# A change to a kernel

A Trainium2 kernel in Tile for eight cores. Each change is traced through the code before it is run; then its result is given, and at the end why.

## The reference

~~~python
import jax, jax.numpy as jnp
from jax import lax
import numpy as np
D_MODEL = 2048
BATCH = 1
SEQ = 512
DEPTH = 1
D_MIX = D_MODEL
WIDTH_A = D_MIX // 2
WIDTH_B = D_MIX - WIDTH_A
CHUNK = 128
HEADS_A = 8
DH_A = WIDTH_A // HEADS_A
HEADS_B = 16
DH_B = WIDTH_B // HEADS_B
Q_BLOCK = 128
EPS = 1e-6
SPLIT_SIZES = (WIDTH_A, WIDTH_A, WIDTH_A, WIDTH_B, WIDTH_B, WIDTH_B, WIDTH_B, HEADS_B)
D_IN = sum(SPLIT_SIZES)
kernel_name = "hybrid_gmlp_forgetting_attn_block"
def _split_points(sizes):
    pts, acc = [], 0
    for s in sizes[:-1]:
        acc += s
        pts.append(acc)
    return pts
def rms_norm(x, g):
    xf = x.astype(jnp.float32)
    y = xf * lax.rsqrt(jnp.mean(xf * xf, axis=-1, keepdims=True) + EPS)
    return (y * g.astype(jnp.float32)).astype(x.dtype)
def layer_norm(x, g, b):
    xf = x.astype(jnp.float32)
    mu = jnp.mean(xf, axis=-1, keepdims=True)
    xc = xf - mu
    var = jnp.mean(xc * xc, axis=-1, keepdims=True)
    y = xc * lax.rsqrt(var + EPS) * g.astype(jnp.float32) + b.astype(jnp.float32)
    return y.astype(x.dtype)
def chunked_spatial_gating(u, v, ln_g, ln_b, w_s, b_s):
    bsz, s, _ = v.shape
    n = s // CHUNK
    v = layer_norm(v, ln_g, ln_b)
    vc = v.reshape(bsz, n, CHUNK, HEADS_A, DH_A)
    causal = jnp.tril(jnp.ones((CHUNK, CHUNK), dtype=bool))
    w = jnp.where(causal[None], w_s, jnp.zeros_like(w_s))
    mixed = jnp.einsum('hts,bnshd->bnthd', w, vc) + b_s.T[None, None, :, :, None]
    return u * mixed.reshape(bsz, s, WIDTH_A)
def forgetting_attention(q, k, v, f_logit, b_f):
    bsz, s, _ = q.shape
    nb = s // Q_BLOCK
    to_heads = lambda t: t.reshape(bsz, s, HEADS_B, DH_B).transpose(0, 2, 1, 3)
    q, k, v = to_heads(q), to_heads(k), to_heads(v)
    log_f = jax.nn.log_sigmoid(f_logit.astype(jnp.float32) + b_f.astype(jnp.float32))
    F = jnp.cumsum(log_f, axis=1).transpose(0, 2, 1)
    qb = q.reshape(bsz, HEADS_B, nb, Q_BLOCK, DH_B).transpose(2, 0, 1, 3, 4)
    Fb = F.reshape(bsz, HEADS_B, nb, Q_BLOCK).transpose(2, 0, 1, 3)
    k_pos = jnp.arange(s)
    scale = DH_B ** -0.5
    def block(args):
        qi, Fi, i = args
        q_pos = i * Q_BLOCK + jnp.arange(Q_BLOCK)
        logits = jnp.einsum('bhqd,bhkd->bhqk', qi, k).astype(jnp.float32) * scale
        logits = logits + (Fi[..., :, None] - F[..., None, :])
        logits = jnp.where(q_pos[:, None] >= k_pos[None, :], logits, -jnp.inf)
        p = jax.nn.softmax(logits, axis=-1)
        return jnp.einsum('bhqk,bhkd->bhqd', p.astype(v.dtype), v)
    out = lax.map(block, (qb, Fb, jnp.arange(nb)))
    return out.transpose(1, 0, 3, 2, 4).reshape(bsz, s, WIDTH_B)
def setup_float32(seed: int = 0) -> dict:
    key = jax.random.key(0)
    ks = jax.random.split(key, 16)
    f32 = jnp.float32
    nrm = lambda k, shape: jax.random.normal(k, shape, dtype=f32)
    row_scale = (1.0 / jnp.sqrt(jnp.arange(1, CHUNK + 1, dtype=f32)))[None, None, :, None]
    b_f = jnp.linspace(1.0, 5.0, HEADS_B, dtype=f32)[None, :] + 0.1 * nrm(ks[11], (DEPTH, HEADS_B))
    return {
        "x": nrm(ks[0], (BATCH, SEQ, D_MODEL)),
        "c": nrm(ks[1], (BATCH, D_MODEL)),
        "norm_g": 1.0 + 0.1 * nrm(ks[2], (DEPTH, D_MODEL)),
        "w_ada": nrm(ks[3], (DEPTH, D_MODEL, 3 * D_MODEL)) * D_MODEL ** -0.5,
        "b_ada": 0.01 * nrm(ks[4], (DEPTH, 3 * D_MODEL)),
        "w_in": nrm(ks[5], (DEPTH, D_MODEL, D_IN)) * D_MODEL ** -0.5,
        "ln_v_g": 1.0 + 0.1 * nrm(ks[6], (DEPTH, WIDTH_A)),
        "ln_v_b": 0.01 * nrm(ks[7], (DEPTH, WIDTH_A)),
        "w_s": nrm(ks[8], (DEPTH, HEADS_A, CHUNK, CHUNK)) * row_scale,
        "b_s": 1.0 + 0.1 * nrm(ks[9], (DEPTH, HEADS_A, CHUNK)),
        "b_f": b_f,
        "w_out": nrm(ks[10], (DEPTH, D_MIX, D_MODEL)) * D_MIX ** -0.5,
        "final_g": 1.0 + 0.1 * nrm(ks[12], (D_MODEL,)),
    }
def reference_float32(x, c, norm_g, w_ada, b_ada, w_in, ln_v_g, ln_v_b, w_s, b_s, b_f, w_out, final_g):
    cond = jax.nn.silu(c)
    pts = _split_points(SPLIT_SIZES)
    for l in range(DEPTH):
        mod = cond @ w_ada[l] + b_ada[l]
        shift, scale, gate = jnp.split(mod, 3, axis=-1)
        h = rms_norm(x, norm_g[l]) * (1.0 + scale[:, None, :]) + shift[:, None, :]
        z = h @ w_in[l]
        u_a, v_a, g_a, q_b, k_b, v_b, g_b, f_b = jnp.split(z, pts, axis=-1)
        y_a = chunked_spatial_gating(jax.nn.gelu(u_a, approximate=False),
                                     jax.nn.gelu(v_a, approximate=False),
                                     ln_v_g[l], ln_v_b[l], w_s[l], b_s[l]) * jax.nn.silu(g_a)
        y_b = forgetting_attention(q_b, k_b, v_b, f_b, b_f[l]) * jax.nn.silu(g_b)
        y = jnp.concatenate([y_a, y_b], axis=-1) @ w_out[l]
        x = x + gate[:, None, :] * y
    return rms_norm(x, final_g)
_drawn_inputs = setup_float32
def setup_float32(seed=0):
    import zlib
    import numpy as np
    out = dict(_drawn_inputs(seed))
    spreads = {}
    factors = {'b_ada': 4.974, 'ln_v_b': 8.0}
    for name, (base, spread) in spreads.items():
        noise = np.random.default_rng([zlib.crc32(name.encode()), seed]).standard_normal(out[name].shape)
        drawn = base * np.exp(spread * noise) if base else spread * noise
        out[name] = __import__('jax').numpy.asarray(drawn.astype(out[name].dtype))
    for name, factor in factors.items():
        out[name] = (out[name] * factor).astype(out[name].dtype)
    return out
def setup_inputs():
    return {k: jnp.asarray(v).astype(jnp.bfloat16) for k, v in setup_float32(0).items()}
def reference(**inputs):
    out = reference_float32(**{k: v.astype(jnp.float32) for k, v in inputs.items()})
    return jax.tree.map(lambda v: v.astype(jnp.bfloat16), out)
~~~

## The kernel

This version passes the check below.

~~~python
from contextlib import ExitStack
from concourse import mybir
import concourse.bass as bass
from concourse.kernels.custom_comms.operand import DstId, remote_transfer
from concourse.kernels.custom_comms.subchip_allgather import plan
from concourse.libnrt import PhysicalAddress
bf = mybir.dt.bfloat16
f32 = mybir.dt.float32
i32 = mybir.dt.int32
ACT = mybir.ActivationFunctionType
ALU = mybir.AluOpType
AX = mybir.AxisListType
ET = mybir.EngineType
PS = bass.MemoryType.PSUM
EPS = 1e-6
NEG = -1.0e30
def input_shard_spec():
    r = ("core_a", "core_b", "hbm")
    return {
        "c": (None, r),
        "w_ada": (None, r, None),
        "ln_v_g": (None, r),
        "ln_v_b": (None, r),
        "w_s": (None, r, None, None),
        "b_s": (None, r, None),
        "b_f": (None, r),
        "w_out": (None, None, r),
        "final_g": (r,),
    }
def kernel(tc, ins, outs):
    nc = tc.nc
    x, c, w_ada, b_ada, w_in = ins["x"], ins["c"], ins["w_ada"], ins["b_ada"], ins["w_in"]
    out = outs[0]
    V, S, T, G, D = nc.vector, nc.scalar, nc.tensor, nc.gpsimd, nc.sync
    dep = lambda a, b: tc.add_manual_dep(
        a.ins, b.ins.name, mybir.DependencyInfo(mybir.DependencyClass.Sync, mybir.DependencyReason.DATA), reason="order")
    with ExitStack() as es:
        sb = es.enter_context(tc.tile_pool(name="sb", bufs=1))
        rot = es.enter_context(tc.tile_pool(name="rot", bufs=2))
        rot3 = es.enter_context(tc.tile_pool(name="rot3", bufs=4))
        pz = es.enter_context(tc.tile_pool(name="pz", bufs=4, space=PS))
        pq = es.enter_context(tc.tile_pool(name="pq", bufs=2, space=PS))
        pt = es.enter_context(tc.tile_pool(name="pt", bufs=1, space=PS))
        pm = es.enter_context(tc.tile_pool(name="pm", bufs=1, space=PS))
        def t(shape, dt, name):
            return sb.tile(shape, dt, name=name)
        modr = t([128, 9, 32], f32, "modr")
        xq = [t([128, 4, 8, 64], bf, f"xq{q}") for q in range(4)]
        x1r = t([128, 2, 4, 2, 68], bf, "x1r")
        R01 = t([128, 2, 2, 256], bf, "R01")
        R2 = t([128, 2, 256], bf, "R2")
        R3 = t([128, 2, 256], bf, "R3")
        str_ = t([128, 8, 8], f32, "statr")
        gr = t([128, 8, 2], f32, "gater")
        yr = [t([128, 8, 2, 128], bf, f"yr{i}") for i in range(4)]
        fr = [t([128, 8, 129], f32, f"fr{i}") for i in range(3)]
        fr3 = [t([128, 8, 65], f32, f"frh{i}") for i in range(2)]
        ident = t([128, 128], bf, "ident")
        G.memset(ident[:], 0.0)
        G.affine_select(out=ident[:], in_=ident[:], compare_op=ALU.not_equal, fill=1.0, base=0,
                        pattern=[[-1, 128]], channel_multiplier=1)
        eps = t([128, 1], f32, "eps")
        G.memset(eps[:], EPS)
        ones = t([128, 128], f32, "ones")
        G.memset(ones[:], 1.0)
        triu = t([128, 128], f32, "triu")
        G.affine_select(out=triu[:], in_=ones[:], compare_op=ALU.is_ge, fill=0.0, base=0,
                        pattern=[[1, 128]], channel_multiplier=-1)
        mneg = t([128, 128], bf, "mneg")
        G.memset(mneg[:], 0.0)
        G.affine_select(out=mneg[:], in_=mneg[:], compare_op=ALU.is_ge, fill=NEG, base=0,
                        pattern=[[-1, 128]], channel_multiplier=1)
        idf = t([128, 128], f32, "idf")
        G.tensor_copy(out=idf[:], in_=ident[:])
        qa, ka = x1r[:, 0], x1r[:, 1]
        zx1 = t([128, 2, 4, 2, 68], bf, "zx1")
        G.memset(zx1[:], 8.0)
        scr = t([128, 4], f32, "scr")
        dummy = t([128, 512], bf, "dummy")
        G.memset(dummy[:], 0.0)
        es.enter_context(nc.allow_low_precision(reason="bf16 data path"))
        cc = es.enter_context(tc.collective(
            replica_groups=[list(range(8))],
            shared_outs=[modr[:, 0:8]] + [b[:] for b in (*xq, x1r, R01, R2, R3, str_, gr, *yr, *fr, *fr3)],
            sems=20))
        sems = list(cc.sems)
        def bcast(o, i, **kw):
            s = sems.pop(0)
            n = cc.remote_dma_broadcast_einops(o, i, remote_sem=s, **kw)
            trig = cc.last_trigger
            cc.wait_inc(s, n, acquire=[o])
            return trig
        def pairx(o, i):
            s = sems.pop(0)
            for arm in tc.SwitchCoreId([ET.Pool], n=128):
                me = plan(2, arm.node_id_4 & 1)[arm.pa.phys]
                tr_ = []
                for d, w in enumerate(me.writes):
                    pa = PhysicalAddress.from_phys(w.dst)
                    tr_.append(remote_transfer(dst_ids=[DstId(rid=pa.rid, pnc=pa.pnc)], dma_engine_mask=w.engines,
                                               remote_sem=s.sem, src=i[:, d], dst=o[:, me.rank]))
                cc.remote_dma_fused(tr_)
            cc.wait_inc(s, 16, acquire=[o])
        es.enter_context(tc.manual_schedule(engines={ET.PE, ET.Activation, ET.DVE, ET.SP}))
        chain = []
        def load(o, i, gate=4):
            d = D.dma_start(out=o, in_=i)
            if len(chain) >= gate:
                dep(d, chain[-gate])
            chain.append(d)
            return d
        pid = D.partition_id()
        xown = t([64, 2048], bf, "xown")
        D.dma_start(out=xown[:], in_=x[0, bass.ds(pid * 64, 64), :])
        cc2 = t([128, 2], bf, "cc2")
        pack = t([64, 128], bf, "pack")
        wada = [t([128, 2, 2, 1024], bf, f"wada{s}") for s in range(2)]
        wadg = t([128, 2, 2048], bf, "wadg")
        ada_src = w_ada[0, :, 0:4096].rearrange("(k p) (g h c) -> p h k g c", p=128, g=2, h=2)
        S.dma_start(out=wada[0][:, 0, 0], in_=ada_src[:, 0, 0, 0])
        S.dma_start(out=cc2[:], in_=c[0, :].rearrange("(k p) -> p k", p=128))
        S.dma_start(out=wada[0][:, 0, 1], in_=ada_src[:, 0, 0, 1])
        S.activation(out=scr[:, 0:1], in_=eps[:], func=ACT.Gelu)
        load(wada[0][:, 1], ada_src[:, 0, 1])
        D.dma_start(out=pack[0:48, :], in_=b_ada[0, :].rearrange("(k p) -> k p", p=128))
        D.dma_start(out=pack[48:64, :], in_=ins["norm_g"][0, :].rearrange("(k p) -> k p", p=128))
        bsT = t([128, 1], bf, "bsT")
        lng = t([128, 128], bf, "lng")
        lnb = t([128, 128], bf, "lnb")
        bfb = t([128, 2], bf, "bfb")
        wsn = t([128, 128], bf, "wsn")
        fgb = t([128, 256], bf, "fgb")
        w1 = t([128, 16, 386], bf, "w1")
        w2 = t([128, 16, 512], bf, "w2")
        par = pid % 2
        wr = w_in[0].rearrange("(k p) c -> p k c", p=128)
        fsrc = w_in[0, :, bass.ds(pid * 2 + 7168, 2)].rearrange("(k p) c -> p k c", p=128)
        o1 = pid * 128 + par * 896 + 3072
        o2 = pid * 128 + par * 1920
        o3 = pid * 128 + par * 896 + 5120
        ova = pid * 128 + 1024
        def ld1(k, n, flip=False):
            ps_ = [(256, 128, ova), (0, 256, o1)]
            for d, w, o in (ps_[::-1] if flip else ps_):
                load(w1[:, k:k + n, d:d + w], wr[:, k:k + n, bass.ds(o, w)])
        def ld2(k, n):
            for d, o in ((0, o2), (256, o3)):
                load(w2[:, k:k + n, d:d + 256], wr[:, k:k + n, bass.ds(o, 256)])
        load(wada[1][:, 0], ada_src[:, 1, 0])
        load(wada[1][:, 1], ada_src[:, 1, 1])
        ld1(0, 4)
        load(w1[:, :, 384:386], fsrc)
        la = chain[-2]
        D.dma_start(out=bfb[:], in_=ins["b_f"][0, :].unsqueeze(0).to_broadcast([128, 2]))
        lb = []
        ld1(4, 4)
        lb.append(chain[-1])
        ld1(8, 4)
        lb.append(chain[-1])
        ld1(12, 4, True)
        lb.append(chain[-1])
        nw2 = len(chain)
        ld2(0, 4)
        D.dma_start(out=wsn[:], in_=ins["w_s"][0, 0])
        D.dma_start(out=bsT[:], in_=ins["b_s"][0, 0, :].unsqueeze(1))
        ld2(4, 4)
        lx = len(chain)
        ld2(8, 4)
        ld2(12, 4)
        lx = chain[lx:lx + 1]
        load(wadg[:], w_ada[0, :, 4096:6144].rearrange("(k p) c -> p k c", p=128))
        bgb = t([128, 256], bf, "bgb")
        wo = t([128, 16, 256], bf, "wo")
        xs = t([128, 4, 256], bf, "xs")
        D.dma_start(out=bgb[:], in_=b_ada[0, bass.ds(pid * 256 + 4096, 256)].unsqueeze(0).to_broadcast([128, 256]))
        D.dma_start(out=lng[:], in_=ins["ln_v_g"][0, :].unsqueeze(0).to_broadcast([128, 128]))
        D.dma_start(out=lnb[:], in_=ins["ln_v_b"][0, :].unsqueeze(0).to_broadcast([128, 128]))
        load(wo[:, 0:8], ins["w_out"][0, 0:1024].rearrange("(k p) c -> p k c", p=128))
        load(wo[:, 8:16], ins["w_out"][0, 1024:2048].rearrange("(k p) c -> p k c", p=128))
        load(xs[:], x[0, :, bass.ds(pid * 256, 256)].rearrange("(n p) c -> p n c", p=128))
        D.dma_start(out=fgb[:], in_=ins["final_g"][:].unsqueeze(0).to_broadcast([128, 256]))
        th = t([128, 2], f32, "th")
        ch = t([128, 2], f32, "ch")
        cO = t([128, 2], bf, "cO")
        S.activation(out=th[:], in_=cc2[:], func=ACT.Tanh, scale=0.5)
        V.tensor_scalar(out=ch[:], in0=cc2[:], scalar1=0.5, scalar2=None, op0=ALU.mult)
        V.scalar_tensor_tensor(out=cO[:], in0=th[:], scalar=1.0, in1=ch[:], op0=ALU.add, op1=ALU.mult)
        S.activation(out=scr[:, 1:2], in_=eps[:], func=ACT.Sqrt)
        xn = t([64, 2048], bf, "xn")
        sq = xn
        ssum = t([64, 2], f32, "ssum")
        rst = t([64, 1], f32, "rst")
        h0 = 1088
        S.activation(out=sq[:, 0:h0], in_=xown[:, 0:h0], func=ACT.Square, accum_out=ssum[:, 0:1])
        V.scalar_tensor_tensor(out=sq[:, h0:2048], in0=xown[:, h0:2048], scalar=1.0, in1=xown[:, h0:2048],
                               op0=ALU.mult, op1=ALU.mult, accum_out=ssum[:, 1:2])
        V.tensor_scalar(out=ssum[:, 1:2], in0=ssum[:, 1:2], scalar1=1.0 / 2048, scalar2=EPS, op0=ALU.mult, op1=ALU.add)
        S.activation(out=rst[:], in_=ssum[:, 0:1], func=ACT.Sqrt, scale=1.0 / 2048, bias=ssum[:, 1:2])
        V.reciprocal(out=rst[:], in_=rst[:])
        packT = t([128, 64], f32, "packT")
        ps = pt.tile([128, 64], bf, name="t")
        T.transpose(out=ps[:], in_=pack[:], identity=ident[0:64, 0:64])
        S.copy(out=packT[:], in_=ps[:])
        xnT = t([128, 16, 64], bf, "xnT")
        def own(q):
            V.tensor_scalar(out=xn[:, q * 512:(q + 1) * 512], in0=xown[:, q * 512:(q + 1) * 512],
                            scalar1=rst[:], scalar2=None, op0=ALU.mult)
            pp = pq.tile([128, 4, 64], bf, name="q")
            for k in range(4):
                T.transpose(out=pp[:, k, :], in_=xn[:, (q * 4 + k) * 128:(q * 4 + k + 1) * 128],
                            identity=ident[0:64, 0:64])
            return pp
        def own2(q, pp):
            tt = V.tensor_tensor(out=xnT[:, q * 4:(q + 1) * 4, :], in0=pp[:],
                            in1=packT[:, 48 + q * 4:52 + q * 4].unsqueeze(2).to_broadcast([128, 4, 64]), op=ALU.mult)
            return tt
        def xsend(q):
            return bcast(xq[q][:], xnT[:, q * 4:(q + 1) * 4, :], repeat="R p k t -> S p k R t")
        hT = t([128, 16, 512], bf, "hT")
        ms = t([128, 32], f32, "ms")
        def gemv(s):
            gp = pt.tile([128, 16], f32, name="t")
            for g in range(2):
                for j in range(8):
                    col = g * 8 + j
                    for kk in range(2):
                        T.matmul(out=gp[:, col:col + 1], lhsT=wada[s][:, kk, g, j * 128:(j + 1) * 128],
                                 rhs=cO[:, kk:kk + 1], start=(kk == 0), stop=(kk == 1))
            S.copy(out=ms[:, s * 16:(s + 1) * 16], in_=gp[:])
        def make_h(k):
            V.tensor_scalar(out=hT[:, k, :], in0=xq[k // 4][:, k % 4].rearrange("p r t -> p (r t)"),
                            scalar1=asc[:, k // 8, 8 + k % 8:9 + k % 8], scalar2=asc[:, k // 8, k % 8:k % 8 + 1], op0=ALU.mult, op1=ALU.add)
        def warm(n):
            wz = pt.tile([128, 512], f32, name="t")
            for _ in range(n):
                T.matmul(out=wz[:], lhsT=ident[:], rhs=dummy[:], start=True, stop=True)
        asc = t([128, 2, 16], f32, "asc")
        for s in range(2):
            G.tensor_copy(out=modr[:, 8, s * 16:s * 16 + 8], in_=packT[:, s * 8:8 + s * 8])
            G.tensor_scalar(out=modr[:, 8, s * 16 + 8:s * 16 + 16], in0=packT[:, 16 + s * 8:24 + s * 8], scalar1=1.0,
                            scalar2=None, op0=ALU.add)
        gemv(0)
        p0 = own(0)
        p1_ = own(1)
        gemv(1)
        own2(0, p0)
        xsend(0)
        bcast(modr[:, 0:8], ms[:], repeat="R p f -> S p R f")
        lx1 = own2(1, p1_)
        dep(lb[0], lx1)
        xsend(1)
        p2_ = own(2)
        dep(lb[1], own2(2, p2_))
        xsend(2)
        p3_ = own(3)
        dep(lb[2], own2(3, p3_))
        xsend(3)
        warm(6)
        V.tensor_reduce(out=asc[:].rearrange("p s f -> p (s f)"), in_=modr[:].rearrange("p r f -> p f r"), axis=AX.X,
                        op=ALU.add)
        make_h(0)
        make_h(1)
        z1 = [pz.tile([128, 512], f32, name="z") for _ in range(4)]
        def p1(k, n):
            T.matmul(out=z1[n][:, 0:386], lhsT=hT[:, k, n * 128:(n + 1) * 128], rhs=w1[:, k, :],
                     start=(k == 0), stop=False, skip_group_check=True)
        def p1c(g, lo, hi, n):
            for k in range(g * 4, g * 4 + 4):
                T.matmul(out=z1[n][:, lo:hi], lhsT=hT[:, k, n * 128:(n + 1) * 128], rhs=w1[:, k, lo:hi],
                         start=False, stop=(k == 15), skip_group_check=True)
        def p1k(k):
            for n in range(4):
                p1(k, n)
        p1k(0)
        make_h(2)
        make_h(3)
        p1k(1)
        p1k(2)
        p1k(3)
        parts = ((256, 386), (0, 256))
        for g in (1, 2):
            for k in range(4 * g, 4 * g + 4):
                make_h(k)
            for lo, hi in parts:
                for n in range(4):
                    p1c(g, lo, hi, n)
        for k in range(12, 16):
            make_h(k)
        va = t([128, 4, 128], f32, "va")
        vb = t([128, 4, 128], bf, "vb")
        st = t([128, 8], f32, "st")
        vsq = t([128, 128], bf, "vsq")
        fz = t([128, 4, 2], f32, "fz")
        S.activation(out=scr[:, 0:1], in_=eps[:], func=ACT.Gelu)
        for n in range(4):
            p1c(3, 0, 256, n)
            e = (S.copy if n % 2 else V.tensor_copy)(
                out=zx1[:, :, n, :, 0:64], in_=z1[n][:, 0:256].rearrange("p (d h c) -> p d h c", d=2, h=2))
        dep(lx[0], e)
        pairx(x1r[:], zx1[:])
        for n in range(4):
            p1c(3, 256, 386, n)
            V.tensor_tensor(out=fz[:, n], in0=z1[n][:, 384:386], in1=bfb[:], op=ALU.add)
            S.activation(out=va[:, n], in_=z1[n][:, 256:384], func=ACT.Gelu, accum_out=st[:, n:n + 1])
        for n in range(4):
            V.scalar_tensor_tensor(out=vsq[:], in0=va[:, n], scalar=1.0, in1=va[:, n], op0=ALU.mult, op1=ALU.mult,
                                   accum_out=st[:, 4 + n:5 + n])
        bcast(str_[:], st[:], repeat="R p f -> S p R f")
        z2 = {}
        def p2(k, n):
            if n not in z2:
                z2[n] = pz.tile([128, 512], f32, name="z")
            T.matmul(out=z2[n][:], lhsT=hT[:, k, n * 128:(n + 1) * 128], rhs=w2[:, k, :],
                     start=(k == 0), stop=(k == 15))
        def pair(*ks):
            for k in ks:
                p2(k, 0)
                p2(k, 1)
        fa = t([128, 8], f32, "fa")
        S.activation(out=fa[:], in_=fz[:].rearrange("p n h -> p (n h)"), func=ACT.Softplus, scale=-1.0)
        S.activation(out=scr[:, 1:2], in_=eps[:], func=ACT.Exp)
        qT = t([67, 2, 512], bf, "qT")
        kT = t([67, 2, 512], bf, "kT")
        def tr(src, h):
            ps = (pq if h else pt).tile([128, 512], bf, name="q" if h else "t")
            for n in range(4):
                T.transpose(out=ps[0:67, n * 128:(n + 1) * 128], in_=src[:, n, h, 0:67], identity=ident[:])
            if src is qa:
                V.tensor_scalar(out=qT[:, h, :], in0=ps[0:67, :], scalar1=0.125, scalar2=None, op0=ALU.mult)
            else:
                (S.copy if h else V.tensor_copy)(out=kT[:, h, :], in_=ps[0:67, :])
        pair(0, 1, 2)
        Fp = pm.tile([128, 512], f32, name="m")
        T.matmul(out=Fp[:, 0:8], lhsT=triu[:], rhs=fa[:], start=True, stop=False, skip_group_check=True)
        for m in range(3):
            T.matmul(out=Fp[:, 2 * m + 2:8], lhsT=ones[:],
                     rhs=fa[:, 2 * m:2 * m + 2].unsqueeze(1).to_broadcast([128, 3 - m, 2]),
                     start=False, stop=(m == 2), skip_group_check=True)
        pair(3)
        nF = t([128, 4, 2], f32, "nF")
        Fv = Fp[:, 0:8].rearrange("p (n h) -> p n h", h=2)
        V.tensor_copy(out=ka[:, :, :, 64], in_=Fv)
        V.tensor_tensor(out=nF[:], in0=Fv, in1=ka[:, :, :, 64], op=ALU.subtract)
        V.tensor_copy(out=ka[:, :, :, 65], in_=nF[:])
        V.tensor_tensor(out=ka[:, :, :, 66], in0=nF[:], in1=ka[:, :, :, 65], op=ALU.subtract)
        tr(qa, 0)
        tr(qa, 1)
        pair(4)
        tr(ka, 0)
        tr(ka, 1)
        gp = pt.tile([128, 16], f32, name="t")
        for j in range(16):
            for kk in range(2):
                T.matmul(out=gp[:, j:j + 1], lhsT=wadg[:, kk, j * 128:(j + 1) * 128],
                         rhs=cO[:, kk:kk + 1], start=(kk == 0), stop=(kk == 1))
        gms = t([128, 16], f32, "gms")
        V.tensor_copy(out=gms[:], in_=gp[:])
        bcast(gr[:], gms[:], rearrange="R p (S j) -> S p R j")
        wsT = t([128, 128], bf, "wsT")
        ps = pm.tile([128, 128], bf, name="m")
        T.transpose(out=ps[:], in_=wsn[:], identity=ident[:])
        V.tensor_copy(out=wsT[:], in_=ps[:])
        G.affine_select(out=wsT[:], in_=wsT[:], compare_op=ALU.is_ge, fill=0.0, base=0,
                        pattern=[[1, 128]], channel_multiplier=-1)
        PT = {}
        rs = {}
        Pt = {}
        sbk = []
        def score(i):
            n, h = units[i]
            L = (n + 1) * 128
            sp = sbk[i % 4]
            T.matmul(out=sp[:, 0:L], lhsT=qT[:, h, n * 128:L], rhs=kT[:, h, 0:L], start=True, stop=False,
                     skip_group_check=True)
            T.matmul(out=sp[:, n * 128:L], lhsT=ident[:], rhs=mneg[:], start=False, stop=True,
                     skip_group_check=True)
            nm = t([128, 1], f32, f"nm{n}{h}")
            V.tensor_reduce(out=nm[:], in_=sp[:, 0:L], axis=AX.X, op=ALU.max, negate=True)
            P = Pt[n, h] = rot3.tile([128, 512], bf, name="P")
            r = rs[n, h] = t([128, 1], f32, f"rs{n}{h}")
            S.activation(out=P[:, 0:L], in_=sp[:, 0:L], func=ACT.Exp, bias=nm[:], accum_out=r[:])
        def ptr(i):
            n, h = units[i]
            L = (n + 1) * 128
            P, r = Pt[n, h], rs[n, h]
            ptp = (pm if i % 2 else pt).tile([128, 512], bf, name="m" if i % 2 else "t")
            for m in range(n + 1):
                T.transpose(out=ptp[:, m * 128:(m + 1) * 128], in_=P[:, m * 128:(m + 1) * 128], identity=ident[:])
            p = PT[n, h] = t([128, 512], bf, f"PT{n}{h}")
            if h and n != 3:
                S.mul(p[:, 0:L], ptp[:, 0:L], 0.5)
            else:
                V.tensor_scalar(out=p[:, 0:L], in0=ptp[:, 0:L], scalar1=0.5, scalar2=None, op0=ALU.mult)
            V.reciprocal(out=r[:], in_=r[:])
        units = [(n, h) for n in (3, 2, 1, 0) for h in range(2)]
        sr = t([128, 8], f32, "sr")
        mu = t([128, 4], f32, "mu")
        var = t([128, 4], f32, "var")
        rv = t([128, 4], f32, "rv")
        hv = t([128, 4], f32, "hv")
        wv = t([128, 4], f32, "wv")
        vl = t([128, 4, 128], bf, "vl")
        def ln_a():
            V.tensor_reduce(out=sr[:], in_=str_[:].rearrange("p r f -> p f r"), axis=AX.X, op=ALU.add)
            G.tensor_scalar(out=mu[:], in0=sr[:, 0:4], scalar1=1.0 / 1024, scalar2=None, op0=ALU.mult)
            G.tensor_tensor(out=var[:], in0=mu[:], in1=mu[:], op=ALU.mult)
            G.tensor_scalar(out=hv[:], in0=sr[:, 4:8], scalar1=1.0 / 1024, scalar2=None, op0=ALU.mult)
            G.tensor_tensor(out=var[:], in0=hv[:], in1=var[:], op=ALU.subtract)
            G.tensor_scalar(out=var[:], in0=var[:], scalar1=0.0, scalar2=EPS, op0=ALU.max, op1=ALU.add)
        def ln_b():
            V.tensor_scalar(out=rv[:].bitcast(i32), in0=var[:].bitcast(i32), scalar1=1, scalar2=None,
                            op0=ALU.arith_shift_right)
            V.tensor_scalar(out=rv[:].bitcast(i32), in0=rv[:].bitcast(i32), scalar1=-1, scalar2=0x5F3759DF,
                            op0=ALU.mult, op1=ALU.add)
            G.tensor_scalar(out=hv[:], in0=var[:], scalar1=-0.5, scalar2=None, op0=ALU.mult)
            for _ in range(3):
                G.tensor_tensor(out=wv[:], in0=rv[:], in1=rv[:], op=ALU.mult)
                G.tensor_tensor(out=wv[:], in0=wv[:], in1=hv[:], op=ALU.mult)
                G.tensor_scalar(out=wv[:], in0=wv[:], scalar1=1.5, scalar2=None, op0=ALU.add)
                G.tensor_tensor(out=rv[:], in0=rv[:], in1=wv[:], op=ALU.mult)
        def ln_c():
            for n in range(4):
                G.tensor_scalar(out=va[:, n], in0=va[:, n], scalar1=mu[:, n:n + 1], scalar2=rv[:, n:n + 1],
                                op0=ALU.subtract, op1=ALU.mult)
        def ln_d():
            V.tensor_tensor(out=va[:], in0=va[:], in1=lng[:].unsqueeze(1).to_broadcast([128, 4, 128]), op=ALU.mult)
            V.tensor_tensor(out=vl[:], in0=va[:], in1=lnb[:].unsqueeze(1).to_broadcast([128, 4, 128]), op=ALU.add)
        ln_a()
        sbk += [pz.tile([128, 512], f32, name="z"), pz.tile([128, 512], f32, name="z")]
        sbk += [pq.tile([128, 512], f32, name="q"), pq.tile([128, 512], f32, name="q")]
        pair(5)
        score(0)
        score(1)
        pair(6)
        score(2)
        ln_b()
        ln_c()
        pair(7)
        score(3)
        ptr(0)
        pair(8)
        score(4)
        ptr(1)
        pair(9)
        score(5)
        ptr(2)
        pair(10)
        score(6)
        ptr(3)
        pair(11)
        score(7)
        S.activation(out=scr[:, 2:3], in_=eps[:], func=ACT.Gelu)
        ptr(4)
        pair(12)
        ptr(5)
        pair(13)
        ptr(6)
        pair(14)
        ptr(7)
        pair(15)
        mx = t([128, 512], f32, "mx")
        yT = [t([128, 2, 128], bf, f"yT{n}") for n in range(4)]
        ys = [t([128, 256], bf, f"y{n}") for n in range(4)]
        zs01 = t([128, 2, 2, 256], bf, "zs01")
        zs2 = t([128, 2, 256], bf, "zs2")
        zs3 = t([128, 2, 256], bf, "zs3")
        zs = [zs01[:, :, 0], zs01[:, :, 1], zs2[:], zs3[:]]
        R = [R01[:, :, 0], R01[:, :, 1], R2[:], R3[:]]
        sgs = {}
        def zev(n):
            z = z2[n][:].rearrange("p (x d c) -> p d x c", x=2, d=2)
            o = zs[n].rearrange("p d (x c) -> p d x c", x=2)
            (V.tensor_copy if n == 1 else S.copy)(out=o[:, :, 0], in_=z[:, :, 0])
            (V.tensor_copy if n in (1, 3) else S.copy)(out=o[:, :, 1], in_=z[:, :, 1])
        def ev(n):
            tg = rot.tile([128, 256], f32, name="tg")
            gu = t([128, 128], f32, f"gu{n}")
            sg = t([128, 2, 128], f32, f"sg{n}")
            S.activation(out=tg[:], in_=R[n][:, 1], func=ACT.Tanh, scale=0.5)
            S.activation(out=gu[:], in_=R[n][:, 0, 0:128], func=ACT.Gelu)
            V.scalar_tensor_tensor(out=sg[:].rearrange("p g c -> p (g c)"), in0=tg[:], scalar=1.0, in1=R[n][:, 1],
                                   op0=ALU.add, op1=ALU.mult)
            sgs[n] = (gu, sg)
        def ya(n):
            gu, sg = sgs[n]
            V.tensor_tensor(out=gu[:], in0=gu[:], in1=mx[:, n * 128:(n + 1) * 128], op=ALU.mult)
            V.tensor_tensor(out=ys[n][:, 0:128], in0=gu[:], in1=sg[:, 0], op=ALU.mult)
        def pv(n):
            o = pq.tile([128, 512], f32, name="q")
            for h in range(2):
                for m in range(n + 1):
                    T.matmul(out=o[:, h * 64:(h + 1) * 64], lhsT=PT[n, h][:, m * 128:(m + 1) * 128],
                             rhs=R[m][:, 0, 128 + h * 64:192 + h * 64], start=(m == 0), stop=(m == n))
            for h in range(2):
                V.scalar_tensor_tensor(out=ys[n][:, 128 + h * 64:192 + h * 64], in0=o[:, h * 64:(h + 1) * 64],
                                       scalar=rs[n, h][:], in1=sgs[n][1][:, 1, h * 64:(h + 1) * 64],
                                       op0=ALU.mult, op1=ALU.mult)
        def ytr(n):
            ps = pt.tile([128, 256], bf, name="t")
            for a in range(2):
                T.transpose(out=ps[:, a * 128:(a + 1) * 128], in_=ys[n][:, a * 128:(a + 1) * 128], identity=ident[:])
            V.tensor_copy(out=yT[n][:], in_=ps[:].rearrange("p (a t) -> p a t", a=2))
            bcast(yr[n][:], yT[n][:], repeat="R p a t -> S p R a t")
        def z2r(n, a, b):
            for k in range(a, b):
                p2(k, n)
        gate = t([128, 256], f32, "gate")
        def wmul(e, i, n):
            e.tensor_tensor(out=wo[:, i:i + n], in0=wo[:, i:i + n],
                            in1=gate[:].unsqueeze(1).to_broadcast([128, n, 256]), op=ALU.mult)
        zev(0)
        zev(1)
        pairx(R01[:], zs01[:])
        gsum = t([128, 2], f32, "gsum")
        V.tensor_reduce(out=gsum[:], in_=gr[:].rearrange("p r f -> p f r"), axis=AX.X, op=ALU.add)
        dg = t([128, 2, 128], f32, "dg")
        for j in range(2):
            V.tensor_scalar(out=dg[:, j], in0=idf[:], scalar1=gsum[:, j:j + 1], scalar2=None, op0=ALU.mult)
        z2r(2, 0, 4)
        grow = pm.tile([128, 512], f32, name="m")
        for j in range(2):
            T.matmul(out=grow[:, j * 128:(j + 1) * 128], lhsT=ones[:], rhs=dg[:, j], start=True, stop=True)
        V.tensor_tensor(out=gate[:], in0=grow[:, 0:256], in1=bgb[:], op=ALU.add)
        ln_d()
        for i in range(0, 16, 2):
            wmul(G, i, 2)
        z2r(2, 4, 10)
        mp = pq.tile([128, 512], f32, name="q")
        for n in range(4):
            T.matmul(out=mp[:, n * 128:(n + 1) * 128], lhsT=wsT[:], rhs=vl[:, n], start=True, stop=True)
        bs2 = t([128, 1], f32, "bs2")
        V.tensor_scalar(out=bs2[:], in0=bsT[:], scalar1=0.5, scalar2=None, op0=ALU.mult)
        S.activation(out=mx[:], in_=mp[:], func=ACT.Identity, scale=0.5, bias=bs2[:])
        z2r(2, 10, 16)
        ev(0)
        ev(1)
        zev(2)
        pairx(R2[:], zs2[:])
        pv(0)
        pv(1)
        ya(0)
        ya(1)
        z2r(3, 0, 6)
        ytr(0)
        z2r(3, 6, 8)
        ytr(1)
        z2r(3, 8, 16)
        zev(3)
        pairx(R3[:], zs3[:])
        ev(2)
        ya(2)
        pv(2)
        ops = {}
        def oproj(n, js):
            if n not in ops:
                ops[n] = pz.tile([128, 512], f32, name="z")
            for j in js:
                T.matmul(out=ops[n][:, 0:256], lhsT=yr[n][:, j % 8, j // 8, :], rhs=wo[:, j, :], start=(j == 0), stop=False)
            if js[-1] == 15:
                T.matmul(out=ops[n][:, 0:256], lhsT=ident[:], rhs=xs[:, n], start=False, stop=True)
        def oev(n):
            op = ops[n]
            snd = rot.tile([128, 129], f32, name="snd")
            junk = rot.tile([128, 256], f32, name="junk")
            S.activation(out=junk[:], in_=op[:, 0:256], func=ACT.Square, accum_out=snd[:, 128:129])
            V.tensor_tensor(out=snd[:, 0:128].bitcast(bf), in0=op[:, 0:256], in1=fgb[:], op=ALU.mult)
            bcast(fr[n][:], snd[:], repeat="R p f -> S p R f")
        def fin(n):
            sst = rot.tile([128, 1], f32, name="sst")
            V.tensor_reduce(out=sst[:], in_=fr[n][:, :, 128:129].rearrange("p r f -> p (r f)"), axis=AX.X, op=ALU.add)
            S.activation(out=sst[:], in_=sst[:], func=ACT.Sqrt, scale=1.0 / 2048, bias=eps[:])
            V.reciprocal(out=sst[:], in_=sst[:])
            o = xq[n][:].rearrange("p k r t -> p (k r t)").rearrange("p (r c) -> p r c", r=8)
            V.tensor_scalar(out=o, in0=fr[n][:, :, 0:128].bitcast(bf), scalar1=sst[:], scalar2=None, op0=ALU.mult)
            return D.dma_start(out=out[0, n * 128:(n + 1) * 128, :], in_=xq[n][:].rearrange("p k r t -> p (k r t)"))
        oproj(0, range(0, 5))
        ytr(2)
        oproj(0, range(5, 16))
        oev(0)
        ev(3)
        S.activation(out=scr[:, 3:4], in_=eps[:], func=ACT.Sqrt)
        ya(3)
        oproj(1, range(0, 10))
        pv(3)
        ytr(3)
        oproj(1, range(10, 16))
        oev(1)
        fin(0)
        oproj(2, range(16))
        oev(2)
        last = []
        for hf in range(2):
            op = pz.tile([128, 512], f32, name="z")
            c0 = hf * 128
            for j in range(16):
                T.matmul(out=op[:, 0:128], lhsT=yr[3][:, j % 8, j // 8, :], rhs=wo[:, j, c0:c0 + 128],
                         start=(j == 0), stop=False)
            T.matmul(out=op[:, 0:128], lhsT=ident[:], rhs=xs[:, 3, c0:c0 + 128], start=False, stop=True)
            snd = t([128, 65], f32, f"snh{hf}")
            junk = rot.tile([128, 256], f32, name="junk")
            S.activation(out=junk[:, 0:128], in_=op[:, 0:128], func=ACT.Square, accum_out=snd[:, 64:65])
            last.append(V.tensor_tensor(out=snd[:, 0:64].bitcast(bf), in0=op[:, 0:128], in1=fgb[:, c0:c0 + 128],
                                        op=ALU.mult))
            bcast(fr3[hf][:], snd[:], repeat="R p f -> S p R f")
            if hf == 0:
                dep(fin(1), last[0])
        dep(fin(2), last[1])
        sst = t([128, 2], f32, "sst3")
        for hf in range(2):
            V.tensor_reduce(out=sst[:, hf:hf + 1], in_=fr3[hf][:, :, 64:65].rearrange("p r f -> p (r f)"),
                            axis=AX.X, op=ALU.add)
        ss = t([128, 1], f32, "ss3")
        V.tensor_tensor(out=ss[:], in0=sst[:, 0:1], in1=sst[:, 1:2], op=ALU.add)
        S.activation(out=ss[:], in_=ss[:], func=ACT.Sqrt, scale=1.0 / 2048, bias=eps[:])
        V.reciprocal(out=ss[:], in_=ss[:])
        o = xq[3][:].rearrange("p k r t -> p (k r t)").rearrange("p (r h c) -> p r h c", r=8, h=2)
        for rr in range(2):
            for hf in range(2):
                V.tensor_scalar(out=o[:, rr * 4:rr * 4 + 4, hf], in0=fr3[hf][:, rr * 4:rr * 4 + 4, 0:64].bitcast(bf),
                                scalar1=ss[:], scalar2=None, op0=ALU.mult)
            (S if rr else D).dma_start(out=out[0, 384:512, rr * 1024:(rr + 1) * 1024],
                                       in_=xq[3][:].rearrange("p k r t -> p (k r t)")[:, rr * 1024:(rr + 1) * 1024])
~~~

## The check

Each version is built for the chip and then run in the instruction-level simulator with its race detector on. The run must end, and the outputs must be finite and agree with the reference within bounds. A version can fail by a data race, a semaphore race, a deadlock, NaN or inf, wrong values, a read of memory that it has not written, or a refusal by the build. The simulator fills memory that was never written with NaN and refuses most reads of bytes that still belong to an earlier tile. Tile gives a tile its slot at its first write; tiles of one tag take their slots in the order in which the code first writes them, while other ready work may be reordered; a deadlock over slots is found when the kernel is built.

## Change 1, to the kernel above

~~~diff
--- before.py
+++ after.py
@@ -44,7 +44,7 @@
         pm = es.enter_context(tc.tile_pool(name="pm", bufs=1, space=PS))
         def t(shape, dt, name):
             return sb.tile(shape, dt, name=name)
-        modr = t([128, 9, 32], f32, "modr")
+        modr = [t([128, 9, 16], f32, f"modr{s}") for s in range(2)]
         xq = [t([128, 4, 8, 64], bf, f"xq{q}") for q in range(4)]
         x1r = t([128, 2, 4, 2, 68], bf, "x1r")
         R01 = t([128, 2, 2, 256], bf, "R01")
@@ -81,8 +81,8 @@
         es.enter_context(nc.allow_low_precision(reason="bf16 data path"))
         cc = es.enter_context(tc.collective(
             replica_groups=[list(range(8))],
-            shared_outs=[modr[:, 0:8]] + [b[:] for b in (*xq, x1r, R01, R2, R3, str_, gr, *yr, *fr, *fr3)],
-            sems=20))
+            shared_outs=[b[:, 0:8] for b in modr] + [b[:] for b in (*xq, x1r, R01, R2, R3, str_, gr, *yr, *fr, *fr3)],
+            sems=21))
         sems = list(cc.sems)
         def bcast(o, i, **kw):
             s = sems.pop(0)
@@ -147,19 +147,16 @@
             for d, o in ((0, o2), (256, o3)):
                 load(w2[:, k:k + n, d:d + 256], wr[:, k:k + n, bass.ds(o, 256)])
         load(wada[1][:, 0], ada_src[:, 1, 0])
-        load(wada[1][:, 1], ada_src[:, 1, 1])
         ld1(0, 4)
+        la = [load(wada[1][:, 1], ada_src[:, 1, 1])]
+        ld1(4, 4, True)
+        la.append(chain[-1])
+        D.dma_start(out=bfb[:], in_=ins["b_f"][0, :].unsqueeze(0).to_broadcast([128, 2]))
         load(w1[:, :, 384:386], fsrc)
-        la = chain[-2]
-        D.dma_start(out=bfb[:], in_=ins["b_f"][0, :].unsqueeze(0).to_broadcast([128, 2]))
-        lb = []
-        ld1(4, 4)
-        lb.append(chain[-1])
-        ld1(8, 4)
-        lb.append(chain[-1])
+        ld1(8, 4, True)
+        la.append(chain[-2])
         ld1(12, 4, True)
-        lb.append(chain[-1])
-        nw2 = len(chain)
+        la.append(chain[-2])
         ld2(0, 4)
         D.dma_start(out=wsn[:], in_=ins["w_s"][0, 0])
         D.dma_start(out=bsT[:], in_=ins["b_s"][0, 0, :].unsqueeze(1))
@@ -217,7 +214,7 @@
         def xsend(q):
             return bcast(xq[q][:], xnT[:, q * 4:(q + 1) * 4, :], repeat="R p k t -> S p k R t")
         hT = t([128, 16, 512], bf, "hT")
-        ms = t([128, 32], f32, "ms")
+        ms = t([128, 2, 16], f32, "ms")
         def gemv(s):
             gp = pt.tile([128, 16], f32, name="t")
             for g in range(2):
@@ -226,7 +223,10 @@
                     for kk in range(2):
                         T.matmul(out=gp[:, col:col + 1], lhsT=wada[s][:, kk, g, j * 128:(j + 1) * 128],
                                  rhs=cO[:, kk:kk + 1], start=(kk == 0), stop=(kk == 1))
-            S.copy(out=ms[:, s * 16:(s + 1) * 16], in_=gp[:])
+            S.copy(out=ms[:, s], in_=gp[:])
+            bcast(modr[s][:, 0:8], ms[:, s], repeat="R p f -> S p R f")
+        def coef(s):
+            V.tensor_reduce(out=asc[:, s], in_=modr[s][:].rearrange("p r f -> p f r"), axis=AX.X, op=ALU.add)
         def make_h(k):
             V.tensor_scalar(out=hT[:, k, :], in0=xq[k // 4][:, k % 4].rearrange("p r t -> p (r t)"),
                             scalar1=asc[:, k // 8, 8 + k % 8:9 + k % 8], scalar2=asc[:, k // 8, k % 8:k % 8 + 1], op0=ALU.mult, op1=ALU.add)
@@ -236,54 +236,54 @@
                 T.matmul(out=wz[:], lhsT=ident[:], rhs=dummy[:], start=True, stop=True)
         asc = t([128, 2, 16], f32, "asc")
         for s in range(2):
-            G.tensor_copy(out=modr[:, 8, s * 16:s * 16 + 8], in_=packT[:, s * 8:8 + s * 8])
-            G.tensor_scalar(out=modr[:, 8, s * 16 + 8:s * 16 + 16], in0=packT[:, 16 + s * 8:24 + s * 8], scalar1=1.0,
-                            scalar2=None, op0=ALU.add)
-        gemv(0)
+            G.tensor_copy(out=modr[s][:, 8, 0:8], in_=packT[:, s * 8:8 + s * 8])
+            G.tensor_scalar(out=modr[s][:, 8, 8:16], in0=packT[:, 16 + s * 8:24 + s * 8], scalar1=1.0, scalar2=None,
+                            op0=ALU.add)
         p0 = own(0)
-        p1_ = own(1)
-        gemv(1)
         own2(0, p0)
         xsend(0)
-        bcast(modr[:, 0:8], ms[:], repeat="R p f -> S p R f")
-        lx1 = own2(1, p1_)
-        dep(lb[0], lx1)
+        gemv(0)
+        p1_ = own(1)
+        dep(la[0], own2(1, p1_))
         xsend(1)
-        p2_ = own(2)
-        dep(lb[1], own2(2, p2_))
-        xsend(2)
-        p3_ = own(3)
-        dep(lb[2], own2(3, p3_))
-        xsend(3)
         warm(6)
-        V.tensor_reduce(out=asc[:].rearrange("p s f -> p (s f)"), in_=modr[:].rearrange("p r f -> p f r"), axis=AX.X,
-                        op=ALU.add)
+        coef(0)
         make_h(0)
         make_h(1)
         z1 = [pz.tile([128, 512], f32, name="z") for _ in range(4)]
-        def p1(k, n):
-            T.matmul(out=z1[n][:, 0:386], lhsT=hT[:, k, n * 128:(n + 1) * 128], rhs=w1[:, k, :],
-                     start=(k == 0), stop=False, skip_group_check=True)
-        def p1c(g, lo, hi, n):
-            for k in range(g * 4, g * 4 + 4):
+        def p1c(ks, lo, hi, n):
+            for k in ks:
                 T.matmul(out=z1[n][:, lo:hi], lhsT=hT[:, k, n * 128:(n + 1) * 128], rhs=w1[:, k, lo:hi],
-                         start=False, stop=(k == 15), skip_group_check=True)
+                         start=(k == 0 or lo == 384 and k == fks[0]), stop=(k == fks[-1] if lo == 384 else k == 15),
+                         skip_group_check=True)
+        fks = list(range(16))
         def p1k(k):
             for n in range(4):
-                p1(k, n)
+                p1c([k], 0, 384, n)
         p1k(0)
+        p2_ = own(2)
         make_h(2)
         make_h(3)
         p1k(1)
+        dep(la[2], own2(2, p2_))
+        xsend(2)
         p1k(2)
+        p3_ = own(3)
         p1k(3)
-        parts = ((256, 386), (0, 256))
-        for g in (1, 2):
-            for k in range(4 * g, 4 * g + 4):
-                make_h(k)
-            for lo, hi in parts:
-                for n in range(4):
-                    p1c(g, lo, hi, n)
+        for k in range(4, 8):
+            make_h(k)
+        dep(la[3], own2(3, p3_))
+        xsend(3)
+        gemv(1)
+        for lo, hi in ((0, 256), (256, 384)):
+            for n in range(4):
+                p1c(range(4, 8), lo, hi, n)
+        coef(1)
+        for k in range(8, 12):
+            make_h(k)
+        for lo, hi in ((0, 256), (256, 384)):
+            for n in range(4):
+                p1c(range(8, 12), lo, hi, n)
         for k in range(12, 16):
             make_h(k)
         va = t([128, 4, 128], f32, "va")
@@ -291,17 +291,29 @@
         st = t([128, 8], f32, "st")
         vsq = t([128, 128], bf, "vsq")
         fz = t([128, 4, 2], f32, "fz")
+        S.activation(out=scr[:, 0:1], in_=eps[:], func=ACT.Softplus)
+        fa = t([128, 8], f32, "fa")
+        for n in range(4):
+            p1c(fks, 384, 386, n)
+            V.tensor_tensor(out=fz[:, n], in0=z1[n][:, 384:386], in1=bfb[:], op=ALU.add)
+        S.activation(out=fa[:], in_=fz[:].rearrange("p n h -> p (n h)"), func=ACT.Softplus, scale=-1.0)
         S.activation(out=scr[:, 0:1], in_=eps[:], func=ACT.Gelu)
         for n in range(4):
-            p1c(3, 0, 256, n)
+            p1c(range(12, 16), 0, 256, n)
             e = (S.copy if n % 2 else V.tensor_copy)(
                 out=zx1[:, :, n, :, 0:64], in_=z1[n][:, 0:256].rearrange("p (d h c) -> p d h c", d=2, h=2))
         dep(lx[0], e)
         pairx(x1r[:], zx1[:])
+        Fp = pm.tile([128, 512], f32, name="m")
+        T.matmul(out=Fp[:, 0:8], lhsT=triu[:], rhs=fa[:], start=True, stop=False, skip_group_check=True)
+        for m in range(3):
+            T.matmul(out=Fp[:, 2 * m + 2:8], lhsT=ones[:],
+                     rhs=fa[:, 2 * m:2 * m + 2].unsqueeze(1).to_broadcast([128, 3 - m, 2]),
+                     start=False, stop=(m == 2), skip_group_check=True)
         for n in range(4):
-            p1c(3, 256, 386, n)
-            V.tensor_tensor(out=fz[:, n], in0=z1[n][:, 384:386], in1=bfb[:], op=ALU.add)
+            p1c(range(12, 16), 256, 384, n)
             S.activation(out=va[:, n], in_=z1[n][:, 256:384], func=ACT.Gelu, accum_out=st[:, n:n + 1])
+        S.activation(out=scr[:, 1:2], in_=eps[:], func=ACT.Exp)
         for n in range(4):
             V.scalar_tensor_tensor(out=vsq[:], in0=va[:, n], scalar=1.0, in1=va[:, n], op0=ALU.mult, op1=ALU.mult,
                                    accum_out=st[:, 4 + n:5 + n])
@@ -316,9 +328,6 @@
             for k in ks:
                 p2(k, 0)
                 p2(k, 1)
-        fa = t([128, 8], f32, "fa")
-        S.activation(out=fa[:], in_=fz[:].rearrange("p n h -> p (n h)"), func=ACT.Softplus, scale=-1.0)
-        S.activation(out=scr[:, 1:2], in_=eps[:], func=ACT.Exp)
         qT = t([67, 2, 512], bf, "qT")
         kT = t([67, 2, 512], bf, "kT")
         def tr(src, h):
@@ -330,12 +339,6 @@
             else:
                 (S.copy if h else V.tensor_copy)(out=kT[:, h, :], in_=ps[0:67, :])
         pair(0, 1, 2)
-        Fp = pm.tile([128, 512], f32, name="m")
-        T.matmul(out=Fp[:, 0:8], lhsT=triu[:], rhs=fa[:], start=True, stop=False, skip_group_check=True)
-        for m in range(3):
-            T.matmul(out=Fp[:, 2 * m + 2:8], lhsT=ones[:],
-                     rhs=fa[:, 2 * m:2 * m + 2].unsqueeze(1).to_broadcast([128, 3 - m, 2]),
-                     start=False, stop=(m == 2), skip_group_check=True)
         pair(3)
         nF = t([128, 4, 2], f32, "nF")
         Fv = Fp[:, 0:8].rearrange("p (n h) -> p n h", h=2)
@@ -348,14 +351,6 @@
         pair(4)
         tr(ka, 0)
         tr(ka, 1)
-        gp = pt.tile([128, 16], f32, name="t")
-        for j in range(16):
-            for kk in range(2):
-                T.matmul(out=gp[:, j:j + 1], lhsT=wadg[:, kk, j * 128:(j + 1) * 128],
-                         rhs=cO[:, kk:kk + 1], start=(kk == 0), stop=(kk == 1))
-        gms = t([128, 16], f32, "gms")
-        V.tensor_copy(out=gms[:], in_=gp[:])
-        bcast(gr[:], gms[:], rearrange="R p (S j) -> S p R j")
         wsT = t([128, 128], bf, "wsT")
         ps = pm.tile([128, 128], bf, name="m")
         T.transpose(out=ps[:], in_=wsn[:], identity=ident[:])
@@ -387,7 +382,7 @@
             for m in range(n + 1):
                 T.transpose(out=ptp[:, m * 128:(m + 1) * 128], in_=P[:, m * 128:(m + 1) * 128], identity=ident[:])
             p = PT[n, h] = t([128, 512], bf, f"PT{n}{h}")
-            if h and n != 3:
+            if h and n == 2:
                 S.mul(p[:, 0:L], ptp[:, 0:L], 0.5)
             else:
                 V.tensor_scalar(out=p[:, 0:L], in0=ptp[:, 0:L], scalar1=0.5, scalar2=None, op0=ALU.mult)
@@ -441,6 +436,14 @@
         pair(8)
         score(4)
         ptr(1)
+        gp = pt.tile([128, 16], f32, name="t")
+        for j in range(16):
+            for kk in range(2):
+                T.matmul(out=gp[:, j:j + 1], lhsT=wadg[:, kk, j * 128:(j + 1) * 128],
+                         rhs=cO[:, kk:kk + 1], start=(kk == 0), stop=(kk == 1))
+        gms = t([128, 16], f32, "gms")
+        V.tensor_copy(out=gms[:], in_=gp[:])
+        bcast(gr[:], gms[:], rearrange="R p (S j) -> S p R j")
         pair(9)
         score(5)
         ptr(2)
@@ -453,8 +456,18 @@
         ptr(4)
         pair(12)
         ptr(5)
+        gate = t([128, 256], f32, "gate")
+        gsum = t([128, 2], f32, "gsum")
+        V.tensor_reduce(out=gsum[:], in_=gr[:].rearrange("p r f -> p f r"), axis=AX.X, op=ALU.add)
+        dg = t([128, 2, 128], f32, "dg")
+        for j in range(2):
+            V.tensor_scalar(out=dg[:, j], in0=idf[:], scalar1=gsum[:, j:j + 1], scalar2=None, op0=ALU.mult)
         pair(13)
         ptr(6)
+        grow = pm.tile([128, 512], f32, name="m")
+        for j in range(2):
+            T.matmul(out=grow[:, j * 128:(j + 1) * 128], lhsT=ones[:], rhs=dg[:, j], start=True, stop=True)
+        V.tensor_tensor(out=gate[:], in0=grow[:, 0:256], in1=bgb[:], op=ALU.add)
         pair(14)
         ptr(7)
         pair(15)
@@ -504,23 +517,13 @@
         def z2r(n, a, b):
             for k in range(a, b):
                 p2(k, n)
-        gate = t([128, 256], f32, "gate")
         def wmul(e, i, n):
             e.tensor_tensor(out=wo[:, i:i + n], in0=wo[:, i:i + n],
                             in1=gate[:].unsqueeze(1).to_broadcast([128, n, 256]), op=ALU.mult)
         zev(0)
         zev(1)
         pairx(R01[:], zs01[:])
-        gsum = t([128, 2], f32, "gsum")
-        V.tensor_reduce(out=gsum[:], in_=gr[:].rearrange("p r f -> p f r"), axis=AX.X, op=ALU.add)
-        dg = t([128, 2, 128], f32, "dg")
-        for j in range(2):
-            V.tensor_scalar(out=dg[:, j], in0=idf[:], scalar1=gsum[:, j:j + 1], scalar2=None, op0=ALU.mult)
         z2r(2, 0, 4)
-        grow = pm.tile([128, 512], f32, name="m")
-        for j in range(2):
-            T.matmul(out=grow[:, j * 128:(j + 1) * 128], lhsT=ones[:], rhs=dg[:, j], start=True, stop=True)
-        V.tensor_tensor(out=gate[:], in0=grow[:, 0:256], in1=bgb[:], op=ALU.add)
         ln_d()
         for i in range(0, 16, 2):
             wmul(G, i, 2)
@@ -544,11 +547,11 @@
         ytr(0)
         z2r(3, 6, 8)
         ytr(1)
+        ev(2)
+        ya(2)
         z2r(3, 8, 16)
         zev(3)
         pairx(R3[:], zs3[:])
-        ev(2)
-        ya(2)
         pv(2)
         ops = {}
         def oproj(n, js):
~~~

### Trace

**Step 1. The hunks in order.**
- `modr` becomes two `[128, 9, 16]` tiles. `shared_outs` lists both and `sems` goes from 20 to 21.
- The loads on SP are reordered. `la` becomes a list of four, `lb` and `nw2` go, and `fsrc` comes after `ld1(4, 4, True)`.
- `ms` becomes `[128, 2, 16]`. `gemv(s)` sends its own half, and `coef(s)` reduces it.
- `own`/`own2`/`xsend`/`gemv(1)` are spread among the first projection's matmuls.
- `p1` is merged into `p1c(ks, lo, hi, n)` with a new `start`. Columns 384:386 become a separate pass over `fks` = 0..15.
- `fz`, `fa` and `Fp` (tag `m`) move earlier, with Softplus and Exp table preloads.
- The gate gemv (`gp`, tag `t`) moves between `ptr(1)` and `ptr(2)`. `gsum`, `dg`, `grow` (tag `m`) and `gate` move around `ptr(6)`.
- `ptr` picks ScalarE only for `h and n == 2`. `ev(2)`, `ya(2)` move before `z2r(3, 8, 16)`.

**Step 2. Semaphore count.** `bcast` and `pairx` each pop one. The pops are `modr` 2, `xq` 4, `x1r` 1, `str_` 1, `gr` 1, `R01`/`R2`/`R3` 3, `yr` 4, `fr` 3, `fr3` 2. The total is 21, equal to `sems=21`.

**Step 3. New names and shapes.** `coef(s)` reads `modr[s]` over 9 rows. Rows 0..7 come from the broadcast `modr[s][:, 0:8]`; row 8 comes from `G.tensor_copy(out=modr[s][:, 8, 0:8]...)` and `G.tensor_scalar(out=modr[s][:, 8, 8:16]...)`. The output `asc[:, s]` is `[128, 16]`, matching `p f r` reduced over r. `make_h(k)` reads `asc[:, k // 8, ...]`: k = 0..7 needs `coef(0)`, k = 8..15 needs `coef(1)`, and both precede. `asc` is assigned in `kernel` before either function is called. Nothing is left unwritten.

**Step 4. Can the new load dependencies close a cycle?** SP stalls at `la[0]` (`wada[1][:, 1]`) until `own2(1, p1_)`. Before that on PE come `own(0)` and `gemv(0)`, which need `xown`, `pack`, `cO` and `wada[0]`, all issued earlier or on the ACT queue.

`la[2]` is `chain[-2]` after `ld1(8, 4, True)`, the q/k part of k = 8..11. It waits for `own2(2)`, which comes after `p1k(0)` on PE; that pass needs `w1[:, 0:4]`, loaded ahead of `la[0]`. `la[3]`, the q/k part for k = 12..15, waits for `own2(3)`, which follows `make_h(4..7)` on DVE. Those need `xq[1]`, sent earlier. The `range(4, 8)` pass needs `ld1(4, 4, True)`, ahead of `la[2]`, and `gemv(1)` needs `la[0]`, already freed. No cycle appears.

**Step 5. PSUM slots.** Tag `t` is written in the order `packT` source, `gemv(0)`, `warm`, `gemv(1)`, then the later ones; each tile's reader precedes the next tile's writer on its queue, and `warm` has no reader. Tag `m` runs `Fp`, the `wsn` transpose, `ptr(1)`, `ptr(3)`, `ptr(5)`, `grow`, `ptr(7)`. `grow` is read by the `gate` add, written before `ptr(7)`. The moved `gp` sits between the `t` tiles of `ptr(0)` and `ptr(2)`, and is drained by `gms` before `ptr(2)`. Tag `q` has two slots, and each `own` tile is drained by its `own2` before two further ones are needed.

**Step 6. Does the first projection still accumulate?** `z1[n]` is `[128, 512]` f32, 2048 bytes, exactly one bank. The flag is `start=(k == 0 or lo == 384 and k == fks[0])`.

Trip k = 0: `p1c([0], 0, 384, n)` has start true. It clears the bank's bits, writes columns 0:384 and sets their bits.
Trips k = 1..3 have start false and add on columns 0:384.
Groups 4..7 and 8..11 write 0:256 and 256:384 with start false, and add. After k = 11, columns 0:384 hold the sum over twelve k values with their bits set.

Then comes `p1c(fks, 384, 386, n)`. At its first trip k = 0, start is true, on columns 384:386 of the same `z1[n]`. Does that reach only the two columns? The Trainium skill's PSUM page says that a `first_mm` matmul clears the written-bits over the whole 2 KiB bank on every quadrant it writes, not merely the bytes written, while leaving the data. M is 128 here, so all four quadrants are cleared. Columns 0:384 keep their twelve-term sums but their bits become clear. Trips k = 1..15 of this pass add on 384:386 only, so those two columns end correct.

**Step 7. What the last trips then do.** `p1c(range(12, 16), 0, 256, n)` has start false at k = 12, since lo is 0 and k is not 0. The bits in 0:256 are clear, so k = 12 overwrites. Trips 13, 14, 15 find the bits set and add. The result is the sum over k = 12..15 alone, a quarter of the contraction. `p1c(range(12, 16), 256, 384, n)` does the same for the v_a columns.

Could the order on PE be otherwise? PE is in `manual_schedule`, so the printed order stands, and the same page states that matmuls complete in program order. All four n have the fks pass before the final group, so every bank loses its sum. `skip_group_check=True` silences any group check by name, so no refusal over an open group follows from these lines.

**Step 8. Consequence.** `zx1` takes the truncated q and k, and `va` the Gelu of truncated v. Logits and the layer-normalised gate branch then use projections over 512 of 2048 input features. Softmax subtracts its row maximum and `var` is clamped at zero before `EPS`, so everything stays finite. The layer norm cannot undo it, because the omitted features are independent terms, and the attention weights differ likewise.

**Step 9. Remaining places.** `fz` reads 384:386 after its own complete pass, needing `fsrc` and all `hT`, both present. Tile orders that DVE read before PE's later writes to the same bank. `Fp` reads `fa` after the Softplus. The moved `gsum` needs `gr`, broadcast several pairs earlier. `ev(2)` needs `R2`, whose `pairx` was issued earlier from `zev(2)`, and `ya(2)` needs `mx` and `sgs[2]`, both present. `PT` evacuation on DVE instead of ScalarE is legal: one PSUM input, bf16 to SBUF.

**Step 10. Weighing.** Loads, semaphores, slots and moved reads close. One fault is certain on every schedule: the second `start` in each `z1` bank clears the bits of an open accumulation, so k = 12 overwrites k = 0..11. The forecast is a run that ends, with finite outputs far from the reference.

Verdict before the run: it gives wrong values (chance of passing: 3 in 100).

### Result

The version gave wrong values.

~~~text
AssertionError: relative error 3.112041e-01 > 2e-2
assert 0.31120407636967373 < 0.02
~~~

## Trying a fix

Steps 6 and 7 already found this fault: the 3.112041e-01 error against 2e-2 is what remains after `start` at `k == fks[0]` on `384:386` makes k = 12 overwrite `0:384` of `z1[n]`. The repair keeps one clearing matmul per bank, at `lo == 0`.

~~~diff
--- before.py
+++ after.py
@@ -255,5 +255,5 @@
             for k in ks:
                 T.matmul(out=z1[n][:, lo:hi], lhsT=hT[:, k, n * 128:(n + 1) * 128], rhs=w1[:, k, lo:hi],
-                         start=(k == 0 or lo == 384 and k == fks[0]), stop=(k == fks[-1] if lo == 384 else k == 15),
+                         start=(k == 0 and lo == 0), stop=(k == fks[-1] if lo == 384 else k == 15),
                          skip_group_check=True)
         fks = list(range(16))
~~~

`p1c([0], 0, 384, n)` still clears each whole bank and sets bits on `0:384` only. The `fks` pass then finds `384:386` clear, overwrites at k = 0 and adds over k = 1..15, while k = 12..15 add onto the kept sums of `0:384`. The patch adds no tile, semaphore or wait. The remaining risk is a second fault in the moved blocks hidden by the wrong values; the first run ended without a race, which makes that unlikely. Chance of passing: 93 in 100.

The patched version passed the check.

The run confirms that one clearing matmul per `z1` bank is enough, and that the loads, semaphores and tags as changed pass in the simulator; the patched version was not run on a chip. The patch cures the fault and keeps the separate pass over `384:386`, so it gives up no part of the change and adds no order. No run tested a moved hunk alone, so none is proven singly.

## Why change 1 failed

The rule comes from the Trainium skill's PSUM page: a `first_mm` matmul clears the written-bits of the whole 2 KiB bank on the quadrants it writes, and a later matmul without it overwrites where the bit is clear.

The original kernel was protected by `z1[n][:, 0:386]` with `start=(k == 0)`: one start covered all columns before any group was open.

A chip would be harmed too: the page measured this on trn2, with no error raised.

The trace in hindsight. The forecast of wrong values was right. Step 6 decided it: it asked whether the start on 384:386 reaches only two columns, and applied the bank-wide clear. Step 7 followed k = 12 to the overwrite. The semaphore count of Step 2 and the tag `m` order of Step 5 hold when recounted. The failing run reached the comparison, which bears out Step 4 on deadlock and Step 10 on a run that ends. The patched version passed with one flag altered, so the closures of Step 9 hold in the simulator as well, and the wrong values hid no second fault that the check sees.

To carry over. When a change splits one PSUM bank's columns into groups started at different times, check that no matmul with `start` true runs in that bank and its quadrants while another group there has begun and still has matmuls to come, even on disjoint columns. A group that has not begun is not harmed: its first matmul may go without `start` if the bits of its columns are still clear.
